# A change to a kernel

A Trainium2 kernel in raw Bass. Each change is traced through the code before it is run; then its result is given, and at the end why.

## The inputs

From the reference program:

~~~python
D_MODEL = 2048
BATCH = 1
SEQ = 256
DEPTH = 1
DEC_BATCH = 8
DEC_SEQ = 1
PAST_LEN = 2048
PAGE_SIZE = 128
A_GROUPS = 8
A_GROUP_DIM = D_MODEL // 16
A_WIDTH = A_GROUPS * A_GROUP_DIM
CHUNK = 128
B_HEADS = 8
B_HEAD_K = 128
B_HEAD_V = D_MODEL // 16
B_KW = B_HEADS * B_HEAD_K
B_VW = B_HEADS * B_HEAD_V
HGRN_CHUNK = 64
N_EXPERTS = 16
N_EXPERT_GROUPS = 4
EXPERTS_PER_GROUP = N_EXPERTS // N_EXPERT_GROUPS
TOP_K = 2
D_FF = D_MODEL // 2
ALPHA = (2.0 * DEPTH) ** 0.25
BETA = (8.0 * DEPTH) ** -0.25
LN_EPS = 1e-5
IN_COLS = 2 * A_WIDTH + 2 * B_KW + 2 * B_VW + 2 * D_MODEL
kernel_name = "hybrid_sgu_hgrn2_grouped_moe_deepnorm_step"
_drawn_inputs = setup_inputs
def setup_inputs(seed: int = 0) -> dict:
    key = jax.random.key(seed)
    ks = jax.random.split(key, 24)
    f32 = jnp.float32
    def nrm(k, shape, scale):
        return scale * jax.random.normal(k, shape, f32)
    return {
        "x_prompt": nrm(ks[0], (BATCH, SEQ, D_MODEL), 1.0),
        "x_sample": nrm(ks[1], (DEC_BATCH, DEC_SEQ, D_MODEL), 1.0),
        "state_hgrn": nrm(ks[2], (DEPTH, DEC_BATCH, B_HEADS, B_HEAD_K, B_HEAD_V), 0.5),
        "w_in": nrm(ks[3], (DEPTH, D_MODEL, IN_COLS), D_MODEL ** -0.5),
        "sgu_ln_g": 1.0 + nrm(ks[4], (DEPTH, A_WIDTH), 0.02),
        "sgu_ln_b": nrm(ks[5], (DEPTH, A_WIDTH), 0.02),
        "w_s": nrm(ks[6], (DEPTH, A_GROUPS, CHUNK, CHUNK), CHUNK ** -0.5),
        "b_s": 1.0 + nrm(ks[7], (DEPTH, A_GROUPS, CHUNK), 0.1),
        "lb_logits": nrm(ks[8], (DEPTH, B_KW), 0.5),
        "hgrn_norm_g": 1.0 + nrm(ks[9], (DEPTH, B_VW), 0.02),
        "w_out_a": nrm(ks[10], (DEPTH, A_WIDTH, D_MODEL), BETA * A_WIDTH ** -0.5),
        "w_out_b": nrm(ks[11], (DEPTH, B_VW, D_MODEL), BETA * B_VW ** -0.5),
        "w_o": nrm(ks[12], (DEPTH, D_MODEL, D_MODEL), BETA * D_MODEL ** -0.5),
        "ln1_g": 1.0 + nrm(ks[13], (DEPTH, D_MODEL), 0.02),
        "ln1_b": nrm(ks[14], (DEPTH, D_MODEL), 0.02),
        "router_w": nrm(ks[15], (D_MODEL, N_EXPERTS), D_MODEL ** -0.5),
        "router_b": nrm(ks[16], (N_EXPERTS,), 0.01),
        "w_gate": nrm(ks[17], (DEPTH, N_EXPERTS, D_MODEL, D_FF), D_MODEL ** -0.5),
        "w_up": nrm(ks[18], (DEPTH, N_EXPERTS, D_MODEL, D_FF), D_MODEL ** -0.5),
        "w_down": nrm(ks[19], (DEPTH, N_EXPERTS, D_FF, D_MODEL), BETA * D_FF ** -0.5),
        "ln2_g": 1.0 + nrm(ks[20], (DEPTH, D_MODEL), 0.02),
        "ln2_b": nrm(ks[21], (DEPTH, D_MODEL), 0.02),
    }
def setup_inputs(seed=0):
    import zlib
    import numpy as np
    out = dict(_drawn_inputs(seed))
    spreads = {}
    factors = {'sgu_ln_g': 22.142,
     'sgu_ln_b': 21.312,
     'hgrn_norm_g': 23.339,
     'ln2_g': 23.55,
     'ln2_b': 22.71,
     'router_b': 2.805,
     'b_s': 4.107}
    for name, (base, spread) in spreads.items():
        noise = np.random.default_rng([zlib.crc32(name.encode()), seed]).standard_normal(out[name].shape)
        drawn = base * np.exp(spread * noise) if base else spread * noise
        out[name] = __import__('jax').numpy.asarray(drawn.astype(out[name].dtype))
    for name, factor in factors.items():
        out[name] = (out[name] * factor).astype(out[name].dtype)
    return out
~~~

## The kernel

This version passes the check below. Parts that the changes do not touch are left out, as marked.

~~~python
from contextlib import ExitStack
import numpy as np
import concourse.bass as bass
from concourse import mybir
F32 = mybir.dt.float32
F32R = mybir.dt.float32r
I32 = mybir.dt.int32
ALU = mybir.AluOpType
ACT = mybir.ActivationFunctionType
AX = mybir.AxisListType
P = 128
D = 2048
NP_ = 256
NS = 8
T = NP_ + NS
KD = D // P
H = 8
W = H * P
FF = D // 2
E = 16
EG = 4
G4 = E // EG
CAP = 64
NOV = (2 * T) // CAP
NOVP = NOV // 2
NPAIR = E // 2
NITEM = E + NOV + 2
ALPHA = 2.0 ** 0.25
EPS = 1e-5
SLOT = 4096
FAR = 8192.0
TINY = 1e-30
GROUPS = [("f", 24, 8), ("q", 16, 8), ("i", 32, 8), ("v", 8, 8), ("g", 40, 8), ("u", 0, 8), ("ga", 48, 16), ("gb", 64, 16)]
N_IN = 80
N_OUT = 32
Q_OUT = N_OUT // 2
QUANTA = N_IN + Q_OUT + KD
QW = KD * P
UNITS = 24
W_FREE = 0
ONCE = 10
UNIT_ORDER = [(0, p, q) for p in (0, 1) for q in range(4)] + [(1, 0, 0)] + [(0, 2, q) for q in range(4)] + [(1, p, q) for p in range(3) for q in range(4) if (p, q) != (0, 0)]
LEVELS = 8
N_SC = 9
WARM_UP = 15
CUTS = (0, 2, 4, 6, 8, 10, 13, 16)
CHUNKS = len(CUTS) - 1
KEEP_WARM = 20
FIRST = 3
def start_of(name):
    n = 0
    for g, _, k in GROUPS:
        if g == name:
            return n
        n += k
    raise KeyError(name)
TILE_COL = [first + j for _, first, tiles in GROUPS for j in range(tiles)]
def tiles_done(q):
    return q + 1 if q < N_IN else N_IN + 2 * (q - N_IN + 1) if q < N_IN + Q_OUT else q + 1 + Q_OUT
def build(nc, x_t, w_in, ws_t, w00, b_s, lng, lnb, lbl, normg, state, woa, wob, wo, ln1g, ln1b, rw, rb,
          wg, wu, wd, ln2g, ln2b, y, st_p, st_s, v_s):
    with ExitStack() as ctx:
        def sem(name):
            return ctx.enter_context(nc.semaphore(name))
        HT = H * T
        where = [16512]
        def place(name, shape):
            words = int(np.prod(shape[1:]))
            t = nc.alloc_sbuf_tensor_at(name, shape, F32, offset=where[0])
            at_byte = where[0]
            where[0] += (words * 4 + 31) // 32 * 32
            return t, at_byte
        def parts(name, shape, at_byte):
            return nc.alloc_sbuf_tensor_at(name, shape, F32R, offset=at_byte)
# ... lines 75 to 81 left out
        def ring_slot(s):
            return low[:, s, :] if s < 4 else high[:, s - 4, :]
        def by_block(slot):
            return slot.rearrange("p (k n) -> p k n", k=8)
        def slot_of(m):
            return (m + 1) % 8
        def first_slot(m):
            return 2 if m == 8 else (m + 3) % 8
# ... lines 90 to 95 left out
        def hi_of(q):
            if FIRST <= q < FIRST + 2:
                return w_early[q - FIRST][:, :]
            return w_hi[q % 3 if q < N_IN + Q_OUT else q % 2]
# ... lines 100 to 103 left out
        def raw_of(q):
            return raw_early if q == FIRST + 1 else raw_w[q % 4]
        def lo_of(q):
            return lo_early[:, :] if q == FIRST + 1 else w_lo[q % 4][:, :]
        def chunk(buf, c):
            return buf.rearrange("p (k n) -> p k n", k=KD)[:, CUTS[c]:CUTS[c + 1], :]
        def chunk_of(buf, q, c):
            return buf[:, CUTS[c]:CUTS[c + 1], P * q:P * q + P]
        def raw_count(q):
            return q // 4 + (1 if q % 4 >= FIRST else 0)
# ... lines 114 to 118 left out
        def fm(region, at, tiles):
            return region[:, at:at + tiles * T].rearrange("p (k t) -> p k t", t=T)
# ... lines 121 to 144 left out
        v_dram = nc.dram_tensor("sample_v", [H, NS, P], F32, kind="Internal").ap()
# ... lines 146 to 148 left out
        def natural(tt, rows, c):
            return x1[rows, tt, 512 * c:512 * c + 512].rearrange("t (w p) -> t p w", w=4)
        def by_four(bank):
            return bank.rearrange("t (p w) -> t w p", w=4)
        def in_four(out):
            return out.rearrange("t (w p) -> t w p", w=4)
# ... lines 155 to 162 left out
        hid_out = hid.rearrange("s (b w f) -> s b w f", b=2, w=2)
        def by_two(bank):
            return bank.rearrange("s (b f w) -> s b w f", b=2, w=2)
        hidt = xtf[:, 512:1024].rearrange("p (j f s) -> p j f s", j=4, f=2)
        ob = xtf[:, 1024:1024 + D]
# ... lines 168 to 171 left out
        ident, _ = place("ident", [P, P])
        ones, _ = place("ones", [P, P])
        before = reg_qg[:, 2 * D:2 * D + P]
        quarter = before
        small, _ = place("small", [P, 648])
        at = [0]
        def take(n):
            a = at[0]
            at[0] += n
            return small[:, a:a + n]
# ... lines 182 to 208 left out
        def rtake(n):
            a = rat[0]
            rat[0] += n
            return rt[:, a:a + n]
        def t3(n=E):
            return rtake(3 * n).rearrange("p (a e) -> p a e", a=3)
# ... lines 215 to 235 left out
        def halves(buf, h, side):
            return buf[:, :, 0:NP_].rearrange("p k (b w x) -> p k b w x", w=2, x=h)[:, :, :, side, :]
        def packed(h, side):
            if h < 32:
                return halves(z, h, side)
            return z[:, :, P * side:P * side + P].rearrange("p k (b x) -> p k b x", x=h)
        def total(buf, h, side):
            return halves(buf, h, side)[:, :, :, h - 1:h].broadcast_to([P, H, NP_ // (2 * h), h])
        psum = [ctx.enter_context(nc.psum_tensor(f"bank{b}", [P, 512], F32)) for b in range(8)]
        x_in = [sem(f"x_in{q}") for q in range(CHUNKS - 1)]; side_in = sem("side_in"); par_in = sem("par_in"); ws_ready = sem("ws_ready"); ln1_in = sem("ln1_in"); router_in = sem("router_in")
        landed = [sem(f"landed{s}") for s in range(8)]
        w_used = sem("w_used"); once_in = {7: sem("once_in7"), 9: sem("once_in9")}
# ... lines 248 to 269 left out
        silu = sem("silu"); hid_ready = sem("hid_ready"); hid_tr = sem("hid_tr"); hid_ev = sem("hid_ev")
        ob_act = sem("ob_act"); ob_dve = sem("ob_dve"); weighted = sem("weighted"); pick_tr = sem("pick_tr"); pick_ev = sem("pick_ev")
        sc_mm = sem("sc_mm"); sc_ev = sem("sc_ev")
        rows_in = sem("rows_in"); gain_mm = sem("gain_mm"); gain_ev = sem("gain_ev"); xg_ready = sem("xg_ready"); shift_ready = sem("shift_ready"); shift_mm = sem("shift_mm"); shift_ev = sem("shift_ev"); rank_two = sem("rank_two"); ya_ready = sem("ya_ready"); ln2q_in = sem("ln2q_in"); quarter_ready = sem("quarter_ready"); s_part = sem("s_part"); s_avg = sem("s_avg"); lob_act = sem("lob_act"); lob_dve = sem("lob_dve"); again = sem("again"); y_ready = sem("y_ready"); ys_ready = sem("ys_ready"); y_out = sem("y_out")
        zeroed = sem("zeroed"); dve_chain = sem("dve_chain")
        I0, V0, U0, GA0, GB0 = (start_of(s) for s in ("i", "v", "u", "ga", "gb"))
        DIAG_AT, I_TR_AT, V_TR_AT = I0 + 1, (I0 + 5, V0), (V0 + 4, V0 + 8)
        LEVEL_AT = [I0 + 4, V0 + 1, V0 + 5, V0 + 10, V0 + 15, V0 + 18, V0 + 21, V0 + 24]
        KFIN_AT, STATE_AT = GA0 + 2, GA0 + 4
        SAMPLE_AT = STATE_AT + 1
        PROD_AT = SAMPLE_AT + 2
        OUT_AT = PROD_AT + 2
        assert PROD_AT + H <= GB0
        SGU_AT = OUT_AT + H - 1
        NORM_AT = SGU_AT + 4
        SUMS_AT = 8
        Y_AT = NORM_AT + 6
        block = ctx.enter_context(nc.Block())
        @block.sync
        def _(sp):
# ... lines 290 to 292 left out
            def weights(experts, m):
                a, part, q = UNIT_ORDER[m]
                rows = (FF if part == 2 else D) // 4
                return (wg, wu, wd)[part][experts[a], q * rows:(q + 1) * rows, :].rearrange("(p k) n -> p (k n)", p=P)
            def first_unit(m):
                sp.dma_start(ring_slot(first_slot(m)), weights((0, 1), m)).then_inc(landed[first_slot(m)], 16)
            def once_unit(m):
                sp.dma_start(once[m], weights((0, 1), m)).then_inc(once_in[m], 16)
# ... lines 301 to 353 left out
            for a, par in enumerate((ln2g, ln2b)):
                for nn in range(4):
                    sp.dma_start(ln2q[32 * nn:32 * nn + 32, a, :], par[512 * nn:512 * nn + 512].partition_broadcast(32)).then_inc(ln2q_in, 16)
            def store(tt, c, made):
                sp.wait_ge(ya_ready if tt else y_ready, made)
                sp.dma_start(y[P * tt:P * tt + P, 512 * c:512 * c + 512], acc[:, tt, 512 * c:512 * c + 512]).then_inc(y_out, 16)
            store(0, 0, 1)
# ... lines 361 to 372 left out
        def _(pool):
            n = [0]
            def link(ins):
                n[0] += 1
                ins.then_inc(pool_chain, 1)
                pool.wait_ge(pool_chain, n[0])
            link(pool.memset(ident[:, :], 0.0))
            link(pool.affine_select(out=ident[:, :], in_=ident[:, :], compare_op=ALU.not_equal, fill=1.0, base=0,
                                    pattern=[[-1, P]], channel_multiplier=1))
            pool.memset(eps, EPS)
            link(pool.memset(mask[:, :, :], 0.0))
            pool.affine_select(out=mask[:, 0, :], in_=mask[:, 0, :], compare_op=ALU.not_equal, fill=1.0, base=0,
                               pattern=[[-1, P]], channel_multiplier=1)
            for lv in range(5):
                h = 1 << lv
                pool.affine_select(out=mask[:, 1 + lv, :], in_=mask[:, 1 + lv, :], compare_op=ALU.is_ge, fill=1.0, base=0,
                                   pattern=[[-h, P // h], [0, h]], channel_multiplier=1)
            link(pool.memset(valid, 1.0))
            link(pool.affine_select(out=valid[:, 2:3], in_=valid[:, 2:3], compare_op=ALU.is_ge, fill=0.0, base=NS - 1,
                                    pattern=[[0, 1]], channel_multiplier=-1))
            link(pool.memset(order, 0.0))
            link(pool.affine_select(out=order, in_=order, compare_op=ALU.is_ge, fill=-TINY, base=0, pattern=[[-1, EG], [1, EG]], channel_multiplier=0))
            for out, base, step, k in ((iota_far, int(FAR), 1, CAP), (ecol, 0, 1, E), (b64, CAP, CAP, 4)):
                link(pool.iota(iota_i[:, 0:k], pattern=[[step, k]], base=base, channel_multiplier=0))
# ... lines 397 to 409 left out
            pool.wait_ge(side_in, 16 * 4)
            link(pool.affine_select(out=wsm, in_=wsm, compare_op=ALU.is_ge, fill=0.0, base=0,
                                    pattern=[[0, H], [1, P]], channel_multiplier=-1))
            pool.nop().then_inc(ws_ready, 1)
            def load_v(h):
                pool.dma_start(vb[h % 2], v_dram[h].partition_broadcast(P)).then_inc(vb_in[h % 2], 16)
# ... lines 416 to 424 left out
            def load_state(h):
                pool.dma_start(s0b[h % 4], state[:, h].rearrange("b k v -> k b v")).then_inc(s0_in[h % 4], 16)
# ... lines 427 to 459 left out
            link(pool.memset(before, 1.0))
            pool.affine_select(out=before, in_=before, compare_op=ALU.is_ge, fill=0.0, base=-1,
                               pattern=[[1, P]], channel_multiplier=-1).then_inc(consts, 1)
            pool.wait_ge(rank_mm, 1)
            link(pool.memset(quarter, 0.0))
            for off in range(-3, 4):
                link(pool.affine_select(out=quarter, in_=quarter, compare_op=ALU.not_equal, fill=0.25, base=32 * off,
                                        pattern=[[-1, P]], channel_multiplier=1))
            pool.nop().then_inc(quarter_ready, 1)
# ... lines 469 to 477 left out
        def _(pe):
# ... lines 479 to 494 left out
            def transposes(done, src, batch, evacuated):
                if batch:
                    pe.wait_ge(evacuated, 3)
                for tt in range(2):
                    for j in range(4):
                        mm = pe.transpose(psum[4 + tt][:, P * j:P * (j + 1)], src[:, 4 * batch + j, P * tt:P * tt + P], ident[:, :])
                    mm.then_inc(done, 1)
                for j in range(4):
                    mm = pe.matmul(psum[6][32 * j:32 * j + NS, 0:P], src[:, 4 * batch + j, 2 * P:2 * P + NS], ident[:, :], start=True, stop=True)
                mm.then_inc(done, 1)
# ... lines 505 to 533 left out
            def v_transposes(batch):
                pe.wait_ge(act_evac, V0 + 4 * batch + 4)
                pe.wait_ge(lvl_cp, 4 * (3 if batch == 0 else 4))
                for tt in range(2):
                    for j in range(4):
                        mm = pe.transpose(psum[4 + tt][:, P * j:P * (j + 1)], vi[:, 4 * batch + j, P * tt:P * tt + P], ident[:, :])
                    mm.then_inc(v_tr, 1)
                for j in range(4):
                    mm = pe.matmul(psum[6][32 * j:32 * j + NS, 0:P], vi[:, 4 * batch + j, 2 * P:2 * P + NS], ident[:, :], start=True, stop=True)
                mm.then_inc(v_tr, 1)
            def side(n):
# ... lines 545 to 608 left out
                if NORM_AT <= n < NORM_AT + 2:
                    for h in range(4 * (n - NORM_AT), 4 * (n - NORM_AT) + 4):
# ... lines 611 to 613 left out
                        else:
                            pe.wait_ge(sgu_ev, 9)
                            pe.wait_ge(o_sq, 1)
                        pe.matmul(b[:, 0:T], ones[:, :], osq[:, h, :], start=True, stop=True).then_inc(n_mm, 1)
            def sample_products(h):
                pe.wait_ge(s_new, h + 1)
                if h >= 2:
                    pe.wait_ge(s_qe, h - 1)
                q_of = fqk.rearrange("p a h b -> p (a h b)")[:, NS * (H + h):NS * (H + h) + 32]
                for j in range(4):
                    mm = pe.matmul(psum[5 + 2 * (h % 2)][32 * j:32 * j + 32, 0:2 * P], q_of, s0b[h % 4][:, 2 * j:2 * j + 2, :], start=True, stop=True)
                mm.then_inc(s_q, 1)
            def sample_out(h):
                pe.wait_ge(s_qe, h + 1)
                for c in range(2):
                    mm = pe.matmul(psum[6][:, NS * h:NS * h + NS], outer[:, P * c:P * c + P], own[:, c, :], start=(c == 0), stop=(c == 1))
                mm.then_inc(s_o, 1)
            def split_of(q, kk):
                pe.wait_ge(lo_ready, q + 1 - FIRST)
                return tuple(w.rearrange("p (k n) -> p k n", k=kk) for w in (hi_of(q), lo_of(q)))
            pe.wait_ge(warm, 1)
            for _ in range(WARM_UP):
                pe.matmul(psum[7][:, 0:P], ones[:, :], ones[:, :], start=True, stop=True)
            for c in range(CHUNKS):
                for n in range(FIRST):
# ... lines 639 to 653 left out
            for r in range(Q_OUT):
# ... lines 655 to 662 left out
                if r == SUMS_AT + 1:
                    pe.wait_ge(rw_ready, 1)
                    for a, w in enumerate((rwg, rwb)):
                        mm = pe.matmul(psum[7][:, KD * E * a:KD * E * (a + 1)], ones[:, :], w.rearrange("p k e -> p (k e)"), start=True, stop=True)
                    mm.then_inc(sums_mm, 1)
            def raw_logits(batch):
                if batch == 0:
                    pe.wait_ge(sums_ready, 1)
                for g in range(4):
                    k = 4 * batch + g
                    mm = pe.matmul(psum[7][32 * g:32 * g + E, 0:T], rwg[:, k, :], xt[:, k, :], start=(batch == 0), stop=(batch == 3))
                return mm
            def to_tm(batch, js=range(4), done=True):
                for tt in range(3):
                    m = P if tt < 2 else NS
                    if batch:
                        pe.wait_ge(h_ev, 3 * (batch - 1) + tt + 1)
                    for j in js:
                        if tt == 2 and batch < 3:
                            mm = pe.matmul(psum[6][32 * j:32 * j + NS, 0:P], xt[:, 4 * batch + j, 2 * P:2 * P + NS], ident[:, :], start=True, stop=True)
                        else:
                            mm = pe.transpose(psum[4 + tt][0:m, P * j:P * (j + 1)], xt[:, 4 * batch + j, P * tt:P * tt + m], ident[:, :])
                    if done:
                        mm.then_inc(h_tr, 1)
            for j in range(KD):
                n = N_IN + N_OUT + j
                hi, lo = split_of(N_IN + Q_OUT + j, KD)
                if j == KD - 1:
                    pe.wait_ge(dve_evac, N_OUT + KD - 2)
                    to_tm(3, range(0, 2))
                gemm_tile(n, [hi[:, k, :] for k in range(KD)], [lo[:, k, :] for k in range(KD)], m_hi, m_lo)
                if j % 4 == 1 and j > 4:
                    pe.wait_ge(dve_evac, N_OUT + j - 1)
                    raw_logits(j // 4 - 1)
                    to_tm(j // 4 - 1)
            pe.wait_ge(half_stats, 1)
            to_tm(3, range(2, 3), done=False)
            pe.wait_ge(dve_evac, N_OUT + KD)
            to_tm(3, range(3, 4))
            raw_logits(3).then_inc(raw_mm, 1)
            def fill(times):
                for _ in range(times):
                    pe.matmul(psum[1][:, 0:P], ones[:, :], ones[:, :], start=True, stop=True)
            fill(2)
            pe.wait_ge(raw_ev, 1)
            for tt in range(3):
                m = P if tt < 2 else NS
                mm = pe.matmul(psum[0][0:m, E * tt:E * (tt + 1)], lg_fm[:, P * tt:P * tt + m], group_sum, start=True, stop=True)
            mm.then_inc(lg_mm, 1)
            fill(KEEP_WARM)
            pe.wait_ge(sel_ready, 1)
            pe.wait_ge(consts, 2)
            pe.matmul(psum[2][:, 0:3 * E], before[:, :], sel.rearrange("p a e -> p (a e)"), start=True, stop=False)
            for s in range(2):
                mm = pe.matmul(psum[2][:, E * (s + 1):3 * E].rearrange("p (a e) -> p a e", e=E), ones[:, :],
                               sel[:, s:s + 1, :].broadcast_to([P, 2 - s, E]), start=False, stop=(s == 1))
            mm.then_inc(rank_mm, 1)
            for s in range(3):
                mm = pe.matmul(psum[3][:, 0:E], ones[:, :], sel[:, s, :], start=(s == 0), stop=(s == 2))
            mm.then_inc(count_mm, 1)
            fill(2)
            def gather_part(p, r):
                b = psum[7 - r % 2]
                pe.wait_ge(g_ev, p * 4 + (r + 1))
                for j in range(4):
                    for tt in range(3):
                        k = 4 * r + j
                        mm = pe.matmul(b[:, P * j:P * (j + 1)], x1[:, tt, P * k:P * k + P],
                                       pick[:, tt, :, :].rearrange("p a s -> p (a s)"), start=(tt == 0), stop=(tt == 2))
                mm.then_inc(g_mm, 1)
            def gather(p, parts):
                pe.wait_ge(picked, p + 1)
                pe.wait_ge(pick_ev, p)
                for r in parts:
                    gather_part(p, r)
            def unit(i, m, first=False):
                if first and m in once:
                    pe.wait_ge(once_in[m], 32)
                    return once[m]
                if first and m < ONCE:
                    pe.wait_ge(landed[first_slot(m)], 16)
                    return ring_slot(first_slot(m))
                pe.wait_ge(landed[slot_of(m)], i * 48 + 16 * ((m - 2) // 8 + 1))
                return ring_slot(slot_of(m))
            def gate_or_up(i, a, part, q, first):
                wt = unit(i, UNIT_ORDER.index((a, part, q)), first).rearrange("p (k n) -> p k n", k=4)
                for kk in range(4):
                    k = 4 * q + kk
                    for half in range(2):
                        mm = pe.matmul(psum[2 * a + part][64 * half:64 * half + 64, :], xg[:, k, CAP * a:CAP * a + CAP],
                                       wt[:, kk, 512 * half:512 * half + 512], start=(k == 0), stop=(k == KD - 1))
                mm.then_inc(w_used, 1)
            def residual(c):
                if c == 0:
                    pe.wait_ge(ln1_in, 16 * 4)
                if c == 1:
                    pe.wait_ge(ob_act, NPAIR * 2 - 1)
                    pe.wait_ge(ob_dve, NPAIR * 2 - 1)
                if c >= 2:
                    pe.wait_ge(res_ev, c - 1)
# ... lines 763 to 786 left out
                            residual(q)
            def pick_transposed(i, first=False):
                pe.wait_ge(weighted, i + 1)
                if not first:
                    pe.wait_ge(sc_ev, i * N_SC)
                for tt in range(3):
                    m = P if tt < 2 else 32
                    mm = pe.transpose(psum[7][:, P * tt:P * tt + m], pick[0:m, tt, :, :].rearrange("p a s -> p (a s)"), ident[0:m, 0:m])
                mm.then_inc(pick_tr, 1)
            def hid_transposed(i, a):
                pe.wait_ge(hid_ready, i * 2 + (a + 1))
                for j in range(4):
                    mm = pe.transpose(psum[2 * a][:, P * j:P * (j + 1)], hid[:, P * j:P * (j + 1)], ident[:, :])
                mm.then_inc(hid_tr, 1)
            def down(i, a, gathered_next=True, first=False):
                if a == 0 and not gathered_next:
                    pe.wait_ge(res_ev, 4)
                pe.wait_ge(hid_ev, i * 2 + (a + 1))
                pe.wait_ge(ob_act, i * 2 + (a + 1))
                pe.wait_ge(ob_dve, i * 2 + (a + 1))
                for q in range(4):
                    wt = unit(i, UNIT_ORDER.index((a, 2, q)), first).rearrange("p (k n) -> p k n", k=2)
                    for kk in range(2):
                        k = 2 * q + kk
                        for nn in range(4):
                            mm = pe.matmul(psum[4 + nn // 2][64 * (nn % 2):64 * (nn % 2) + 64, :], hidt[:, k % 4, k // 4, :],
                                           wt[:, kk, 512 * nn:512 * nn + 512], start=(k == 0), stop=(k == 7))
                    mm.then_inc(w_used, 1)
            def gain_out():
                for c in range(4):
                    rows = slice(32 * c, 32 * c + 2)
                    mm = pe.matmul(psum[c if c < 2 else 4 + c][:, :], ident[rows, 32 * c:32 * c + 1].broadcast_to([2, P]), ln2_rows[rows, :], start=True, stop=True)
                return mm
            def down_last(i):
                pe.wait_ge(rows_in, 16 * 8)
                pe.wait_ge(pick_ev, i + 1)
                gain_out().then_inc(gain_mm, 1)
                hid_transposed(i, 1)
                pe.wait_ge(hid_ev, i * 2 + 2)
                pe.wait_ge(ob_act, i * 2 + 2)
                pe.wait_ge(ob_dve, i * 2 + 2)
                for c in range(4):
                    if c >= 2:
                        pe.wait_ge(lob_act, c - 1)
                        pe.wait_ge(lob_dve, c - 1)
                    wt = by_block(unit(i, 20 + c))
                    for k in range(8):
                        for half in range(2):
                            mm = pe.matmul(psum[4 + c % 2][64 * half:64 * half + 64, 0:256], hidt[:, k % 4, k // 4, :],
                                           wt[:, k, 256 * half:256 * half + 256], start=(k == 0), stop=(k == 7))
                        if c and k == 3:
                            scatter_last(i, c - 1)
                    mm.then_inc(w_used, 1)
                scatter_last(i, 3)
                for nn in range(4):
                    mm = pe.matmul(psum[4][32 * nn:32 * nn + 32, :], pick_t[:, 2 * P:2 * P + 32], ob[:, 512 * nn:512 * nn + 512], start=True, stop=True)
                mm.then_inc(sc_mm, 1)
            def scatter_last(i, c):
                if c < 3:
                    pe.wait_ge(lob_act, c + 1)
                    pe.wait_ge(lob_dve, c + 1)
                else:
                    pe.wait_ge(ob_act, i * 2 + 3)
                    pe.wait_ge(ob_dve, i * 2 + 3)
                if c == 0:
                    pe.wait_ge(gain_ev, 4)
                for tt in range(2):
                    if c:
                        pe.wait_ge(sc_ev, i * N_SC + 2 * (c - 1) + tt + 1)
                    pe.matmul(psum[6 + tt][:, :], pick_t[:, P * tt:P * tt + P], ob[:, 512 * c:512 * c + 512], start=True, stop=True).then_inc(sc_mm, 1)
            def scatter(i):
                pe.wait_ge(ob_act, i * 2 + 3)
                pe.wait_ge(ob_dve, i * 2 + 3)
                pe.wait_ge(pick_ev, i + 1)
                pe.wait_ge(g_ev, i * 4 + 10)
                for nn in range(4):
# ... lines 863 to 871 left out
                if not first and not own:
                    scatter(i - 1)
                if last:
                    pe.wait_ge(res_ev, 4)
                gate_or_up(i, 1, 0, 0, first)
                hid_transposed(i, 0)
                pick_transposed(i, first)
                down(i, 0, not last, first)
                expert(i, 1)
                if last:
                    down_last(i)
                else:
                    gather(i + 1, range(3))
                    hid_transposed(i, 1)
                    gather(i + 1, range(3, 4))
                    down(i, 1)
                    if own:
                        scatter(i)
            pe.wait_ge(picked, 1)
            pair(0, first=True)
            with pe.Fori(1, NPAIR - 1) as i:
                pair(i)
            def sample_average(n):
                pe.wait_ge(s_part, n + 1)
                pe.matmul(psum[0][:, n:n + 1], quarter, mv[:, 2, n:n + 1], start=True, stop=True).then_inc(s_avg, 1)
            def norm_bank(tt, c):
                return psum[(0, 1, 2, 4)[c] if tt == 0 else (5, 6, 7, 3)[c]]
            def carried(c, ready):
                pe.wait_ge(xg_ready, ready)
                pe.matmul(norm_bank(1, c)[:, :], ident[:, :], scaled_acc[:, 1, 512 * c:512 * c + 512], start=True, stop=False)
            def shifted(tt, c):
                rows = slice(32 * c, 32 * c + 2)
                pe.matmul(norm_bank(tt, c)[:, :], shift_rows[rows, P * tt:P * tt + P], ln2_rows[rows, :], start=(tt == 0), stop=True).then_inc(rank_two, 1)
            def last_norm(made):
                carried(0, made + 2)
                pe.wait_ge(sc_ev, (NPAIR - 1) * N_SC + 8)
                carried(1, made + 4)
                pe.wait_ge(shift_ready, 1)
                for tt in range(2):
                    coef = stat[:, 0, 4, 0:2] if tt == 0 else mv[:, 1, 0:3:2]
                    for c in range(4):
                        mm = pe.matmul(psum[0][32 * c:32 * c + 2, P * tt:P * tt + P], coef, ident[:, :], start=True, stop=True)
                mm.then_inc(shift_mm, 1)
                carried(2, made + 5)
                pe.wait_ge(shift_ev, 1)
                shifted(0, 0)
                shifted(1, 1)
                shifted(1, 2)
                pe.wait_ge(sc_ev, NPAIR * N_SC)
                shifted(0, 3)
                shifted(1, 0)
                shifted(0, 1)
                shifted(0, 2)
                pe.wait_ge(quarter_ready, 1)
                pe.wait_ge(y_ready, 1)
                sample_average(0)
                carried(3, made + 7)
                sample_average(1)
                shifted(1, 3)
            pe.wait_ge(plan_ready, 1)
            pairs = pe.value_load(plan[0:1, 0:1], min_val=0, max_val=NOVP)
            pair(NPAIR - 1, last=True)
            with pe.If(pairs < 1):
                last_norm(0)
            with pe.Else():
                gather(NPAIR, range(4))
                with pe.Fori(0, pairs) as j:
                    pair(j + NPAIR, own=True)
                pe.wait_ge(sc_ev, pairs * N_SC + NPAIR * N_SC)
                gain_out().then_inc(gain_mm, 1)
                last_norm(7)
        @block.scalar
        def _(act):
            evac_of = {}
            n = 0
            for name, _, tiles in GROUPS:
                for j in range(tiles):
                    evac_of[n] = (name, j)
                    n += 1
            def hi_part(q):
                if q < QUANTA:
                    if q >= FIRST + 2:
                        ahead = 3 if q < N_IN + Q_OUT + 2 else 2
                        act.wait_ge(gemm, tiles_done(q - ahead))
                    act.wait_ge(raw_in[q % 4], 16 * raw_count(q))
                    act.copy(hi_of(q), raw_of(q)).then_inc(hi_ready, 1)
# ... lines 958 to 969 left out
            def exps(lv):
                if lv:
                    act.wait_ge(lvl_mm, 4 * (lv + 1))
                    act.wait_ge(lvl_up, lv)
                else:
                    act.wait_ge(logf, 1)
                    act.wait_ge(zeroed, 1)
                h = 1 << lv
                act.activation(packed(h, 1), halves(pcum, h, 1), ACT.Exp).then_inc(lvl_exp, 1)
                act.activation(packed(h, 0), halves(scum, h, 0), ACT.Exp).then_inc(lvl_exp, 1)
# ... lines 980 to 1059 left out
            for r, tt in ((0, 0), (0, 1), (0, 2), (1, 0), (1, 1), (1, 2), (3, 2), (2, 0), (2, 1), (2, 2), (3, 0), (3, 1)):
# ... lines 1061 to 1065 left out
                else:
                    act.activation(in_four(out), by_four(psum[4 + tt][0:m, :]), ACT.Identity, bias=bias, scale=scale).then_inc(x1_ready, 1)
            act.sem_inc(ob_act, 1)
            def pair(i, last=False):
                for a in range(2):
                    act.wait_ge(w_used, i * UNITS + (W_FREE + (8, 20)[a]))
                    if last and a:
                        act.activation(hid, psum[2][:, :], ACT.Silu).then_inc(silu, 1)
                    else:
                        act.activation(hid_out, by_two(psum[2 * a][:, :]), ACT.Silu).then_inc(silu, 1)
                    act.wait_ge(hid_tr, i * 2 + (a + 1))
                    act.copy(hidt.rearrange("p j f s -> p (j f s)"), psum[2 * a][:, :]).then_inc(hid_ev, 1)
                    if a == 0:
                        act.wait_ge(pick_tr, i + 1)
                        act.copy(pick_t, psum[7][:, 0:2 * P + 32]).then_inc(pick_ev, 1)
                    if last and a:
                        act.wait_ge(gain_mm, 1)
                        for c in range(4):
                            act.copy(ln2_gain[:, 512 * c:512 * c + 512], psum[c if c < 2 else 4 + c][:, :]).then_inc(gain_ev, 1)
                        act.activation(spare[:, 2:3], eps, ACT.Sqrt)
                        for c in range(4):
                            act.wait_ge(w_used, i * UNITS + (W_FREE + 20 + c + 1))
                            act.copy(ob[64:128, 512 * c:512 * c + 256], psum[4 + c % 2][0:64, 0:256]).then_inc(lob_act if c < 3 else ob_act, 1)
                    else:
                        act.wait_ge(w_used, i * UNITS + (W_FREE + (13, 24)[a]))
                        act.copy(ob[64 * a:64 * a + 64, 0:512], psum[4][0:64, :])
                        act.copy(ob[64 * a:64 * a + 64, 512:1024], psum[4][64:128, :]).then_inc(ob_act, 1)
            with act.Fori(0, NPAIR - 1) as i:
                pair(i)
            pair(NPAIR - 1, last=True)
            act.wait_ge(plan_ready, 1)
            pairs = act.value_load(plan[0:1, 0:1], min_val=0, max_val=NOVP)
            with act.If(pairs > 0):
                with act.Fori(0, pairs) as j:
                    pair(j + NPAIR)
                act.wait_ge(gain_mm, 2)
                for c in range(4):
                    act.copy(ln2_gain[:, 512 * c:512 * c + 512], psum[c if c < 2 else 4 + c][:, :]).then_inc(gain_ev, 1)
                act.wait_ge(again, 3)
            act.wait_ge(l_var, 3)
            act.activation(mv[:, 0:2, 2], mv[:, 0:2, 1], ACT.Sqrt, bias=eps).then_inc(l_std, 1)
            act.wait_ge(shift_mm, 1)
            act.copy(shift_rows[0:98, :], psum[0][0:98, 0:2 * P]).then_inc(shift_ev, 1)
            for made, c in ((2, 1), (3, 2), (5, 0), (8, 3)):
                act.wait_ge(rank_two, made)
                act.activation(acc[:, 1, 512 * c:512 * c + 512], psum[(5, 6, 7, 3)[c]][:, :], ACT.Identity, scale=mv[:, 1, 3:4]).then_inc(ya_ready, 1)
            act.wait_ge(l_var, 4)
            act.activation(mv[:, 2, 2:3], mv[:, 2, 1:2], ACT.Sqrt, bias=eps).then_inc(l_std, 1)
            act.wait_ge(ys_ready, 1)
            for nn in range(2, 4):
                act.dma_start(y[2 * P:2 * P + NS, 512 * nn:512 * nn + 512], acc_s[32 * nn:32 * nn + NS, :]).then_inc(y_out, 16)
        @block.vector
        def _(dve):
            chain = [0]
            def link(ins):
                chain[0] += 1
                ins.then_inc(dve_chain, 1)
                dve.wait_ge(dve_chain, chain[0])
            def lo_to(q_end):
                while lo_next[0] <= min(q_end, QUANTA - 1):
                    q = lo_next[0]
                    dve.wait_ge(hi_ready, q + 1 - FIRST)
                    dve.tensor_tensor(lo_of(q), raw_of(q), hi_of(q).bitcast(F32), ALU.subtract).then_inc(lo_ready, 1)
                    lo_next[0] += 1
            lo_next = [FIRST]
            dve.memset(ones[:, :], 1.0).then_inc(warm, 1)
            dve.memset(up[:, 0:4096], 0.0).then_inc(zeroed, 1)
            for c in range(CHUNKS):
                part = slice(CUTS[c], CUTS[c + 1])
                dve.wait_ge(xh_ready, c + 1)
                dve.tensor_tensor(x_lo[:, part, :], raw_x[:, part, :], x_hi[:, part, :].bitcast(F32), ALU.subtract).then_inc(xl_ready, 1)
                for q in range(FIRST):
                    dve.wait_ge(first_hi, FIRST * c + q + 1)
                    dve.tensor_tensor(chunk_of(lo_first, q, c), chunk_of(first_raw, q, c), chunk(hi_of(q), c).bitcast(F32), ALU.subtract).then_inc(first_lo, 1)
            lo_to(4)
            dve.wait_ge(par_in, 16 * 3)
            dve.wait_ge(consts, 1)
            dve.tensor_tensor(lbw[:, 1, :], lbw[:, 0, :], lbw[:, 0, :], ALU.subtract).then_inc(lb_sub, 1)
            dve.wait_ge(lb_exp, 1)
            link(dve.memset(own, 0.0))
            for c in range(2):
                dve.tensor_copy(own[:, c, c:NS:2], ident[:, c:P:34])
            dve.tensor_reduce(group_sum.unsqueeze(2), ident[:, :].rearrange("p (g e) -> p e g", g=4)[:, 0:E, :], AX.X, ALU.add)
            link(dve.reciprocal(lbw[:, 2, :], lbw[:, 1, :]))
            link(dve.tensor_tensor(lbw[:, 2, :], lbw[:, 1, :], lbw[:, 2, :], ALU.mult))
            link(dve.tensor_tensor(lbw[:, 3, :], lbw[:, 2, :], lbw[:, 2, :], ALU.subtract))
# ... lines 1152 to 1163 left out
            def evac_tm(tr, ev, dst, batch):
                for tt in range(2):
                    dve.wait_ge(tr, 3 * batch + tt + 1)
                    dve.tensor_copy(dst[:, tt, 512 * batch:512 * batch + 512], psum[4 + tt][:, :]).then_inc(ev, 1)
                dve.wait_ge(tr, 3 * batch + 3)
                for j in range(4):
                    at_col = 512 * batch + P * j
                    ins = dve.tensor_copy(dst[0:NS, 2, at_col:at_col + P], psum[6][32 * j:32 * j + NS, 0:P])
                ins.then_inc(ev, 1)
# ... lines 1173 to 1195 left out
            def decay(lv, n):
                h = 1 << lv
                dve.wait_ge(lvl_exp, 2 * lv + 2)
                dve.tensor_tensor(packed(h, 1), packed(h, 1), halves(qf, h, 1), ALU.mult)
                dve.tensor_tensor(packed(h, 0), packed(h, 0), halves(kf, h, 0), ALU.mult).then_inc(lvl_z, 1)
                lo_to(n + 4)
                link(dve.tensor_tensor(halves(scum, h, 0), halves(scum, h, 0), total(pcum, h, 1), ALU.add))
                dve.tensor_tensor(halves(pcum, h, 1), halves(pcum, h, 1), total(pcum, h, 0), ALU.add).then_inc(lvl_up, 1)
                dve.wait_ge(lvl_up, lv + 1)
            def level_done(lv, n):
                lo_to(n + 2)
                copies(lv)
                if lv < 7:
                    lo_to(n + 3)
                    decay(lv + 1, n)
# ... lines 1211 to 1309 left out
            def merged_lo(r):
                dve.wait_ge(mh_ready, r + 1)
                two = slice(2 * r, 2 * r + 2)
                dve.tensor_tensor(m_lo[:, two, :], gb[:, two, :], m_hi[:, two, :].bitcast(F32), ALU.subtract).then_inc(ml_ready, 1)
# ... lines 1314 to 1344 left out
            def h_tm(batch):
                for tt in range(2):
                    dve.wait_ge(h_tr, 3 * batch + tt + 1)
                    dve.bn_stats(stat[:, tt, batch, :], psum[4 + tt][:, :])
                    dve.tensor_copy(in_four(x1[:, tt, 512 * batch:512 * batch + 512]), by_four(psum[4 + tt][:, :])).then_inc(h_ev, 1)
                dve.wait_ge(h_tr, 3 * batch + 3)
                rows = x1[0:NS, 2, 512 * batch:512 * batch + 512]
                for j in range(4):
                    ins = dve.tensor_copy(in_four(rows)[:, :, 32 * j:32 * j + 32], by_four(psum[6][32 * j:32 * j + NS, 0:P]))
                ins.then_inc(h_ev, 1)
                dve.wait_ge(h_ev, 3 * batch + 3)
                dve.bn_stats(stat[0:NS, 2, batch, :], rows)
            def last_stats(half):
                for tt in range(3):
                    m = P if tt < 2 else NS
                    dve.wait_ge(h_tr, 9 + 3 * half + tt + 1)
                    ins = dve.bn_stats(stat[0:m, tt, 3 + half, :], psum[4 + tt][0:m, 256 * half:256 * half + 256])
                return ins
# ... lines 1363 to 1400 left out
            def by_group(a):
                return a.rearrange("p a (g e) -> p (a g) e", e=EG)
            def places(out, values, n, beats):
                link(dve.tensor_tensor(beats, values.unsqueeze(2).broadcast_to([P, n, EG, EG]),
                                       values.unsqueeze(3).broadcast_to([P, n, EG, EG]), ALU.subtract))
                flat = beats.rearrange("p g e f -> p g (e f)")
                link(dve.tensor_tensor(flat, flat, order.rearrange("p e f -> p (e f)").unsqueeze(1).broadcast_to([P, n, EG * EG]), ALU.is_gt))
                link(dve.tensor_reduce(out, beats.rearrange("p g e f -> p (g e) f"), AX.X, ALU.add))
# ... lines 1409 to 1424 left out
            def choose(p):
                dve.tensor_tensor(pick[:, :, :, :], iota_far.unsqueeze(1).unsqueeze(1).broadcast_to([P, 3, 2, CAP]),
                                  sel_at[:, :, bass.ds(p * 2, 2)].unsqueeze(3).broadcast_to([P, 3, 2, CAP]), ALU.is_equal).then_inc(picked, 1)
            def take_gathered(p):
                for r in range(4):
                    dve.wait_ge(g_mm, p * 4 + (r + 1))
                    for k in range(4 * r, 4 * r + 4):
                        ins = dve.tensor_scalar(xg[:, k, :], psum[7 - r % 2][:, P * (k % 4):P * (k % 4) + P], gain_fm[:, 0, k:k + 1], gain_fm[:, 1, k:k + 1],
                                                ALU.mult, ALU.add)
                    ins.then_inc(g_ev, 1)
            dve.sem_inc(ob_dve, 1)
            dve.sem_inc(g_ev, 2)
            choose(0)
# ... lines 1438 to 1461 left out
            def plan_end():
                link(dve.tensor_reduce(planf[:, 0:1], nmore, AX.X, ALU.add))
                link(dve.tensor_scalar(evens, ecol[:, 0:NOVP], 2.0, None, ALU.mult))
                link(dve.tensor_tensor(evens, planf[:, 0:1].broadcast_to([P, NOVP]), evens, ALU.is_gt))
                link(dve.tensor_reduce(planf[:, 0:1], evens, AX.X, ALU.add))
                dve.tensor_copy(plan, planf).then_inc(plan_ready, 1)
            def weigh(p):
                dve.tensor_tensor(pick[:, :, :, :], pick[:, :, :, :], wt_at[:, :, bass.ds(p * 2, 2)].unsqueeze(3).broadcast_to([P, 3, 2, CAP]),
                                  ALU.mult).then_inc(weighted, 1)
            def out_part(i, c):
                dve.wait_ge(w_used, i * UNITS + (W_FREE + 20 + c + 1))
                dve.tensor_copy(ob[64:128, 512 * c + 256:512 * c + 512], psum[4 + c % 2][64:128, 0:256]).then_inc(lob_dve if c < 3 else ob_dve, 1)
            def add_part(i, c):
                for tt in range(2):
                    part = acc[:, tt, 512 * c:512 * c + 512]
                    dve.wait_ge(sc_mm, i * N_SC + (2 * c + tt + 1))
                    dve.tensor_tensor(part, part, psum[6 + tt][:, :], ALU.add).then_inc(sc_ev, 1)
            def stats_part(i, tt, c):
                dve.wait_ge(sc_ev, i * N_SC + (2 * c + tt + 1))
                return dve.bn_stats(stat[:, tt, c, :], acc[:, tt, 512 * c:512 * c + 512])
            def gain_part(tt, c):
                cols = slice(512 * c, 512 * c + 512)
                dve.tensor_tensor(scaled_acc[:, tt, cols], acc[:, tt, cols], ln2_gain[:, cols], ALU.mult).then_inc(xg_ready, 1)
            def hidden(i, a, last=False):
                dve.wait_ge(silu, i * 2 + (a + 1))
                if last:
                    dve.tensor_tensor(hid, hid, psum[3][:, :], ALU.mult).then_inc(hid_ready, 1)
                    return
                dve.tensor_tensor(hid_out, hid_out, by_two(psum[2 * a + 1][:, :]), ALU.mult).then_inc(hid_ready, 1)
            def result(i, a):
                dve.wait_ge(w_used, i * UNITS + (W_FREE + (13, 24)[a]))
                dve.tensor_copy(ob[64 * a:64 * a + 64, 1024:1536], psum[5][0:64, :])
                dve.tensor_copy(ob[64 * a:64 * a + 64, 1536:2048], psum[5][64:128, :]).then_inc(ob_dve, 1)
            def add_scattered(i):
                dve.wait_ge(sc_mm, i * N_SC + 1)
                dve.tensor_tensor(acc_s, acc_s, psum[6][:, :], ALU.add).then_inc(sc_ev, 1)
                for b in range(1, N_SC):
                    tt, nn = divmod(b - 1, 4)
                    part = acc[:, tt, 512 * nn:512 * nn + 512]
                    dve.wait_ge(sc_mm, i * N_SC + (b + 1))
                    dve.tensor_tensor(part, part, psum[6 + b % 2][:, :], ALU.add).then_inc(sc_ev, 1)
            def choose_next(i):
                dve.wait_ge(pick_tr, i + 1)
                choose(i + 1)
# ... lines 1506 to 1585 left out
            def sample_add():
                dve.wait_ge(sc_mm, NPAIR * N_SC)
                dve.tensor_tensor(acc_s, acc_s, psum[4][:, :], ALU.add).then_inc(sc_ev, 1)
            def scaled(c, made):
                cols = slice(512 * c, 512 * c + 512)
                dve.wait_ge(rank_two, made)
                dve.scalar_tensor_tensor(out=acc[:, 0, cols], in0=scaled_acc[:, 0, cols], scalar=mv[:, 0, 3:4], in1=psum[(0, 1, 2, 4)[c]][:, :],
                                         op0=ALU.mult, op1=ALU.add).then_inc(y_ready, 1)
            def last_norm(own):
# ... lines 1595 to 1605 left out
                dve.wait_ge(xg_ready, 8 if own else 15)
                scaled(0, 1)
                scaled(1, 6)
                dve.wait_ge(s_part, 1)
                dve.wait_ge(s_avg, 1)
                link(dve.tensor_tensor(ms[:, 2:3], ms[:, 0:1], psum[0][:, 0:1], ALU.subtract))
                link(dve.tensor_tensor(ms[:, 2:3], ms[:, 2:3], ms[:, 2:3], ALU.mult))
                dve.tensor_tensor(ms[:, 1:2], ms[:, 1:2], ms[:, 2:3], ALU.add).then_inc(s_part, 1)
                scaled(2, 7)
                scaled(3, 4)
                dve.wait_ge(s_avg, 2)
                dve.tensor_copy(ms[:, 0:1], psum[0][:, 0:1])
# ... lines 1618 to 1647 left out
def kernel(**inputs):
# ... lines 1649 to 1670 left out
    for name, v in f32.items():
        arrays[name] = np.ascontiguousarray(v)
        args.append(nc.dram_tensor(name, arrays[name].shape, F32, kind="ExternalInput").ap())
    for name, shape in (("y", (T, D)), ("st_p", (H, P, P)), ("st_s", (NS, H, P, P)), ("v_rows", (NS, W))):
        args.append(nc.dram_tensor(name, shape, F32, kind="ExternalOutput").ap())
# ... lines 1676 to 1680 left out
~~~

## The check

Each version is built for the chip and then run in the instruction-level simulator with its race detector on. The run must end, and the outputs must be finite and agree with the reference within bounds. A version can fail by a data race, a semaphore race, a deadlock, NaN or inf, wrong values, a read of memory that it has not written, or a refusal by the build. The simulator fills memory that was never written with NaN and refuses most reads of bytes that still belong to an earlier tile.

## Change 1, to the kernel above

~~~diff
--- before.py
+++ after.py
@@ -700,9 +700,9 @@
             pe.wait_ge(dve_evac, N_OUT + KD)
             to_tm(3, range(3, 4))
             raw_logits(3).then_inc(raw_mm, 1)
-            def fill(times):
+            def fill(times, bank=psum[1]):
                 for _ in range(times):
-                    pe.matmul(psum[1][:, 0:P], ones[:, :], ones[:, :], start=True, stop=True)
+                    pe.matmul(bank[:, 0:P], ones[:, :], ones[:, :], start=True, stop=True)
             fill(2)
             pe.wait_ge(raw_ev, 1)
             for tt in range(3):
@@ -821,7 +821,9 @@
                 pe.wait_ge(rows_in, 16 * 8)
                 pe.wait_ge(pick_ev, i + 1)
                 gain_out().then_inc(gain_mm, 1)
+                fill(1, psum[5])
                 hid_transposed(i, 1)
+                fill(2, psum[5])
                 pe.wait_ge(hid_ev, i * 2 + 2)
                 pe.wait_ge(ob_act, i * 2 + 2)
                 pe.wait_ge(ob_dve, i * 2 + 2)
@@ -906,13 +908,15 @@
                 carried(0, made + 2)
                 pe.wait_ge(sc_ev, (NPAIR - 1) * N_SC + 8)
                 carried(1, made + 4)
+                carried(2, made + 5)
+                fill(5)
                 pe.wait_ge(shift_ready, 1)
                 for tt in range(2):
                     coef = stat[:, 0, 4, 0:2] if tt == 0 else mv[:, 1, 0:3:2]
                     for c in range(4):
                         mm = pe.matmul(psum[0][32 * c:32 * c + 2, P * tt:P * tt + P], coef, ident[:, :], start=True, stop=True)
                 mm.then_inc(shift_mm, 1)
-                carried(2, made + 5)
+                fill(2)
                 pe.wait_ge(shift_ev, 1)
                 shifted(0, 0)
                 shifted(1, 1)
@@ -1106,11 +1110,15 @@
             act.activation(mv[:, 0:2, 2], mv[:, 0:2, 1], ACT.Sqrt, bias=eps).then_inc(l_std, 1)
             act.wait_ge(shift_mm, 1)
             act.copy(shift_rows[0:98, :], psum[0][0:98, 0:2 * P]).then_inc(shift_ev, 1)
-            for made, c in ((2, 1), (3, 2), (5, 0), (8, 3)):
+            def scaled(c, made):
                 act.wait_ge(rank_two, made)
                 act.activation(acc[:, 1, 512 * c:512 * c + 512], psum[(5, 6, 7, 3)[c]][:, :], ACT.Identity, scale=mv[:, 1, 3:4]).then_inc(ya_ready, 1)
+            scaled(1, 2)
+            scaled(2, 3)
+            scaled(0, 5)
             act.wait_ge(l_var, 4)
             act.activation(mv[:, 2, 2:3], mv[:, 2, 1:2], ACT.Sqrt, bias=eps).then_inc(l_std, 1)
+            scaled(3, 8)
             act.wait_ge(ys_ready, 1)
             for nn in range(2, 4):
                 act.dma_start(y[2 * P:2 * P + NS, 512 * nn:512 * nn + 512], acc_s[32 * nn:32 * nn + NS, :]).then_inc(y_out, 16)
~~~

### Trace

1. The hunks, in order.
- `fill` gains `bank=psum[1]`. It writes `bank[:, 0:P]`; old calls keep bank 1.
- `down_last`: `fill(1, psum[5])` goes between `gain_out()` and `hid_transposed(i, 1)`, and `fill(2, psum[5])` between that and the `hid_ev`, `ob_act`, `ob_dve` waits.
- `last_norm` on PE: `carried(2, made + 5)` (bank 7) moves ahead of `shift_ready`; `fill(5)` and `fill(2)` write bank 1.
- ACT: the four scaled outputs become a function `scaled`; the one for c=3 moves behind the sample `Sqrt` that waits on `l_var` 4.

2. Operands and names. `psum` is a list made before the block, and `fill` is defined before any call of `down_last`. Each fill multiplies `ones` by `ones`, [128,128] each, into 128 columns of one bank, which is 512 bytes and legal. `ones` is the same operand that the other fills read, written by the DVE memset behind `warm`. No semaphore is incremented by a fill, so no count shifts. The local name `scaled` in the ACT block does not touch the DVE function of that name.

3. Moved `carried(2)`: bank 7 first. `norm_bank(1, 2)` is `psum[7]`. Its last reader in the last pair is `add_part` with tt=1, `psum[6 + tt]`, c=3. PE has just passed `pe.wait_ge(sc_ev, (NPAIR - 1) * N_SC + 8)`, which is 63+8=71. `scatter_last` makes eight adds, the eighth being c=3, tt=1. In the direct path that closes bank 7. In the further path PE waits `pairs * N_SC + NPAIR * N_SC` before `gain_out`, and ACT's gain copy of bank 7 (c=3) is the remaining reader.

4. That copy in the further path: could `carried(2, 12)` overwrite bank 7 while ACT still copies column block 3? The old code had the same bank and the threshold `made + 5`, with only `shift_ready` and `shift_mm` before it. DVE's wait on `gain_ev` is in the omitted lines. If it waits for all of `gain_ev`, xg_ready 12 covers the copy. The printed lines do not decide this. The path is taken only when `pairs > 0`, so it stays open and weak.

5. Could the move produce a cycle? PE now needs xg_ready made+5 before it issues the shift matmuls. DVE makes every xg_ready in `gain_part`, and `dve.wait_ge(xg_ready, 8 if own else 15)` stands before `scaled(0, 1)`, the first printed DVE instruction that needs `rank_two`. ACT does `l_std` before `shift_mm`. No printed producer of xg_ready waits for `shift_mm`. Part of `last_norm` on DVE is omitted, but nothing visible closes a cycle.

6. `fill(5)` and `fill(2)` in bank 1. The last reader of bank 1 is ACT's `ln2_gain` copy with c=1. In the direct path `scatter_last(i, 0)` waits `gain_ev` 4, so the copy is complete. In the further path `carried(1, made + 4)` reads `scaled_acc` of column block 1, which was multiplied by `ln2_gain` of that block, so the copy is behind it. The next use is `shifted(0, 1)` with `start=(tt == 0)`, True, over all 512 columns. It overwrites the 128 of the fill. `sample_average` and the shifts use bank 0, not bank 1. These fills close.

7. ACT reorder. `scaled(3, 8)` now stands behind `l_var` 4. DVE's last printed steps wait `s_avg` 2, which comes from `sample_average(1)`; that waits for `s_part` 2, made after DVE's `s_avg` 1. PE's `sample_average(0)` needs `y_ready` 1, from DVE `scaled(0, 1)`. None of these needs ya_ready 4. `rank_two` 8 is the `shifted(1, 3)` right after `sample_average(1)`. SP's fourth tile-1 store merely waits longer. The order of `rank_two` is unchanged: 1 (0,0), 2 (1,1), 3 (1,2), 4 (0,3), 5 (1,0), 6 (0,1), 7 (0,2), 8 (1,3). The ACT calls 2, 3, 5, 8 match. Closed on the printed lines.

8. Bank 5 in `down_last`: who read it last? With i=7, `down(7, 0)` writes `psum[4 + nn // 2]`, nn 2 and 3 going to bank 5. DVE's `result(7, 0)` reads it: `dve.tensor_copy(ob[64 * a:64 * a + 64, 1024:1536], psum[5][0:64, :])` and then `psum[5][64:128, :]`, which increments `ob_dve`. The count begins at 1 by `dve.sem_inc(ob_dve, 1)`, pairs 0 to 6 add 14 for 15, and `result(7, 0)` makes 16. Thus `ob_dve >= i*2+2 = 16` is the fact that bank 5 has been read.

9. Does PE know that fact at `fill(1, psum[5])`? After `down(7, 0)` PE runs `expert(7, 1)`, then `rows_in` 128, `pick_ev` 8, `gain_out`, then the fill. `pick_ev` 8 is ACT's copy of bank 7, issued before ACT waits for w_used 13; it says nothing of DVE. `rows_in` is a DMA count for parameter rows. Ring units wait on `landed`. The residual wait on `ob_dve` is 15, one too low. The old `pe.wait_ge(ob_dve, i * 2 + 2)` stands after both groups of fills. `gain_out` itself avoids bank 5: it uses 0, 1, 6 and 7.

10. Could `expert(7, 1)` hold the missing wait? Part of it is omitted. Its visible piece `gate_or_up` waits only through `unit`, and its banks 2 and 3 need nothing from `result`. No printed line gives an order.

11. The second group. `fill(2, psum[5])` follows `hid_transposed(7, 1)`, which waits `hid_ready` 16 from DVE `hidden(7, 1, last)`. If `result(7, 0)` precedes it on DVE's queue, the Trainium skill's VectorE page says a next op that is held starts only when the pipe has emptied. It also warns that this is no data-visibility fence. These two are probably ordered. The lone fill before the transposes has not even this.

12. Effect. Seven further units of gate and up matmuls usually give DVE time, so the values may come out right. Still, a delayed DVE copy would meet a PE write on the same bank and partitions. The PSUM page of the Trainium skill says that such a pair must be guarded by a semaphore per bank and quadrant, and that the hardware does not arbitrate. If DVE were late, columns 0 to 127 would become 128.0 as well.

13. Weighing. The unordered pair is PE's `fill(1, psum[5])` against DVE's `psum[5]` copies in `result(7, 0)`. It occurs on every run, since `down_last` is unconditional. The open point in step 4 ranks below it. The reservation is a wait in the omitted lines of `expert`, or a detector that sees only overlap in time. The forecast is a data race on bank 5.

Verdict before the run: it fails with a data race (chance of passing: 32 in 100).

### Result

The version failed with a data race.

~~~text
PsumBankConflict: PSUM bank conflict (core 0): PE WRITE(bank5) and the earlier DVE READ(bank5) both use PSUM bank 5, partitions 0-31, and nothing orders them: the earlier instruction is DVE instruction #976 and engine PE is only synchronized with DVE instructions through #975.
Prior Instruction I-11124 : DVE TensorCopy wait:S[w_used]>=181 out=[dt.float32@xt_52_set+2048:[[4224, 64], [1, 512]]] in=[dt.float32@bank5_set:[[512, 64], [1, 512]]] 
Current Instruction I-8156 :  PE Matmult out=[dt.float32@bank5_set:[[512, 128], [1, 128]]] in=[dt.float32@ones_73_set:[[128, 128], [1, 128]], dt.float32@ones_73_set:[[128, 128], [1, 128]]] start_tensor_calc=True stop_tensor_calc=True tile_size=(128, 128) tile_position=(0, 0) 
~~~

## Trying a fix

Steps 8 and 9 found it: DVE #976, with `w_used` >= 181 (7*24+13), is the first bank-5 copy of `result(7, 0)`; PE knows DVE through #975. `ob_dve` 16 must precede `fill(1, psum[5])`; moving that existing wait there covers both copies and both fills.

~~~diff
--- before.py
+++ after.py
@@ -822,4 +822,5 @@
                 pe.wait_ge(pick_ev, i + 1)
                 gain_out().then_inc(gain_mm, 1)
+                pe.wait_ge(ob_dve, i * 2 + 2)
                 fill(1, psum[5])
                 hid_transposed(i, 1)
@@ -827,5 +828,4 @@
                 pe.wait_ge(hid_ev, i * 2 + 2)
                 pe.wait_ge(ob_act, i * 2 + 2)
-                pe.wait_ge(ob_dve, i * 2 + 2)
                 for c in range(4):
                     if c >= 2:
~~~

`ob_dve` starts at 1 and gains 15 through `result(7, 0)`, so 16 proves both bank-5 copies done before any fill there. Their producer `down(7, 0)` is already issued, so the earlier wait closes no cycle, and `gain_mm` is still signalled before it. No count changes. The remaining risk is the moved `carried(2)` or the bank-1 fills in the path with further pairs, where left-out DVE waits matter; it looks small. Chance of passing: 88 in 100.

The patched version passed the check.

The pass confirms that `ob_dve` 16 before the first fill orders it behind both bank-5 copies. The patch cures the fault and keeps every fill and every other hunk. It gives up only the overlap of that fill, and of the PE work after it, with a late DVE copy. The moved `carried(2)` and the bank-1 fills passed only together with the rest, and the patched version was not run on a chip.

## Why change 1 failed

The deciding rule is in the Trainium skill's PSUM page: guard by bank and quadrant with semaphores, as the hardware neither arbitrates nor stalls. Before the change, the `ob_dve` wait stood ahead of the first PE write to bank 5 in `down_last`. If DVE ran late, a chip would raise a collision where the two accesses overlap; where the fill lands first, the copies would take 128.0 from columns 0 to 127 of the bank (not run).

The trace in hindsight. The forecast before the run was right. Step 9 decided it, and step 8's count of 1+14+1 holds.

Step 9 is false in one phrase, that `pick_ev` 8 "says nothing of DVE". ACT's copy waits for `pick_tr` 8, which PE raises after waiting for `weighted` 8, a DVE increment. That still does not cover the bank-5 copies.

Step 10 rested on the left-out part of `expert`; the message settles that no hidden wait orders the pair. Step 11's queue order on DVE was partly assumed. Step 4's doubt about bank 7 is not settled by the failure. The patched version keeps that move and passed the simulator, but the printed lines do not show whether that run took the path with further pairs.

To carry over. When a filler matmul is placed into a PSUM bank ahead of existing waits, find the last read or write of that bank and its quadrants on each other engine, and check that PE is already ordered, by its own wait or through a chain of waits, behind an increment that proves that access done, with a count high enough, before the filler.
